# A change to a kernel

A Trainium2 kernel in Tile. Each change is traced through the code before it is run; then its result is given, and at the end why.

## The inputs

From the reference program:

~~~python
D_MODEL = 4096
BATCH = 1
SEQ = 256
DEPTH = 1
N_BRANCHES = 2
POOL_WIDTH = D_MODEL // 2
CONV_WIDTH = D_MODEL // 2
POOL_WINDOWS = (2, 4, 8, 16)
N_POOL_GROUPS = len(POOL_WINDOWS)
POOL_GROUP_DIM = POOL_WIDTH // N_POOL_GROUPS
CONV_K = 3
NORM_EPS = 1e-6
SPLIT_SIZES = (POOL_WIDTH, POOL_WIDTH, CONV_WIDTH, CONV_WIDTH, CONV_WIDTH, CONV_WIDTH,
               N_BRANCHES * D_MODEL)
PROJ_WIDTH = sum(SPLIT_SIZES)
SPLIT_POINTS = tuple(int(v) for v in np.cumsum(SPLIT_SIZES)[:-1])
kernel_name = "hybrid_pool_shortconv_gated_merge"
_drawn_inputs = setup_inputs
def setup_inputs(seed: int = 0) -> dict:
    key = jax.random.key(seed)
    ks = jax.random.split(key, 11)
    d = D_MODEL
    x = jax.random.normal(ks[0], (BATCH, SEQ, d), jnp.float32)
    norm_w = 1.0 + 0.02 * jax.random.normal(ks[1], (DEPTH, d), jnp.float32)
    w_in = jax.random.normal(ks[2], (DEPTH, d, PROJ_WIDTH), jnp.float32) * d ** -0.5
    pool_w = jax.random.normal(ks[3], (DEPTH, N_POOL_GROUPS, POOL_GROUP_DIM, POOL_GROUP_DIM), jnp.float32) * POOL_GROUP_DIM ** -0.5
    pool_scale = 1.0 + 0.1 * jax.random.normal(ks[4], (DEPTH, POOL_WIDTH), jnp.float32)
    conv_w = jax.random.normal(ks[5], (DEPTH, CONV_K, CONV_WIDTH), jnp.float32) * CONV_K ** -0.5
    conv_b = 0.02 * jax.random.normal(ks[6], (DEPTH, CONV_WIDTH), jnp.float32)
    gate_b = 0.02 * jax.random.normal(ks[7], (DEPTH, N_BRANCHES, d), jnp.float32)
    w_branch = jax.random.normal(ks[8], (DEPTH, N_BRANCHES, POOL_WIDTH, d), jnp.float32) * POOL_WIDTH ** -0.5
    w_out = jax.random.normal(ks[9], (DEPTH, d, d), jnp.float32) * d ** -0.5
    final_norm_w = 1.0 + 0.02 * jax.random.normal(ks[10], (d,), jnp.float32)
    return {"x": x, "norm_w": norm_w, "w_in": w_in, "pool_w": pool_w,
            "pool_scale": pool_scale, "conv_w": conv_w, "conv_b": conv_b,
            "gate_b": gate_b, "w_branch": w_branch, "w_out": w_out,
            "final_norm_w": final_norm_w}
def setup_inputs(seed=0):
    import zlib
    import numpy as np
    out = dict(_drawn_inputs(seed))
    spreads = {}
    factors = {'norm_w': 3.857, 'conv_b': 40.237, 'gate_b': 8.0, 'final_norm_w': 8.125, 'pool_scale': 8.0}
    for name, (base, spread) in spreads.items():
        noise = np.random.default_rng([zlib.crc32(name.encode()), seed]).standard_normal(out[name].shape)
        drawn = base * np.exp(spread * noise) if base else spread * noise
        out[name] = __import__('jax').numpy.asarray(drawn.astype(out[name].dtype))
    for name, factor in factors.items():
        out[name] = (out[name] * factor).astype(out[name].dtype)
    return out
~~~

## The kernel

This version passes the check below. Parts that the changes do not touch are left out, as marked.

~~~python
from collections import deque
from contextlib import ExitStack
import concourse.bass as bass
import concourse.tile as tile
from concourse import mybir
from concourse._compat import with_exitstack
from concourse.masks import make_identity
F32 = mybir.dt.float32
F32R = mybir.dt.float32r
BF16 = mybir.dt.bfloat16
AF = mybir.ActivationFunctionType
ALU = mybir.AluOpType
P = 128
T = 256
D = 4096
HALF = D // 2
NU = 1024
NH = 512
EPS = 1e-6
WINDOWS = (2, 4, 8, 16)
KB = 256
ND, NS, NB = 8, 6, 2
CELLS = 15
NRAW = 3
AHEAD = 4
TICK = 6
WARM = 18
TAIL = 3
SIX5 = "PPPPPSPSPSPSPSPS"
FIRST = (0, 1, 8, 2, 9, 3, 10, 11, 4, 12, 13, 5, 14, 6, 15, 7)
OPENED = 12
SIX4 = "PPPPSPSPSPSPSPSP"
SEVEN3 = "PPPSPSPSPSPSPSPS"
EIGHT3 = "PPPSPSPSSPSPSSPS"
EIGHT = "PSPSPSPSPSPSPSPS"
NINE = "PSPSPSPSSPSPSSPS"
NINE_A = "PSPSSPSPSSPSPSPS"
NINE_B = "PSPSPSPSSPSSPSPS"
HOST = "PPPBPPMMPSPSSPSSPSS"
OUT3 = "PSPSPSPSPSPSSPPP"
B0 = "PPPPSSPS"
B1 = "PSPSPSPP"
@with_exitstack
def hybrid_block(ctx: ExitStack, tc: tile.TileContext, x, xc, prm, rows_in, w_in, pool_w, w_branch, w_out, out):
    nc = tc.nc
    xf, of = x[0], out[0]
    gate_b, final_w = rows_in[0:2], rows_in[2]
    pin = tc.keep_in_program_order
    def act(dst, src, func=AF.Copy, **kw):
        return pin(nc.scalar.activation(dst, src, func, **kw))
    def tt(dst, a, b, op):
        return pin(nc.vector.tensor_tensor(out=dst, in0=a, in1=b, op=op))
    def mul(dst, a, b):
        return tt(dst, a, b, ALU.mult)
    def add(dst, a, b):
        return tt(dst, a, b, ALU.add)
    def sub(dst, a, b):
        return tt(dst, a, b, ALU.subtract)
    def stt(dst, a, s, b, op0, op1, **kw):
        return pin(nc.vector.scalar_tensor_tensor(out=dst, in0=a, scalar=s, in1=b, op0=op0, op1=op1, **kw))
    def load(dst, src):
        return pin(nc.sync.dma_start(dst, src))
    def feed(dst, src):
        return pin(nc.scalar.dma_start(dst, src))
    def move(dst, src):
        return pin(nc.gpsimd.dma_start(dst, src))
    def gather(dst, src):
        return pin(nc.gpsimd.dma_start(dst, src, accum_op=ALU.add))
    const = ctx.enter_context(tc.tile_pool(name="const", bufs=1))
    PSUM = bass.MemoryType.PSUM
    psum = ctx.enter_context(tc.tile_pool(name="psum", bufs=1, space=PSUM))
    dram = ctx.enter_context(tc.tile_pool(name="dram", bufs=1, space=bass.MemoryType.DRAM))
    def sb(name, shape, dt=F32):
        return const.tile(shape, dt, name=name)
    arena = sb("arena", [P, (4 * ND + 7 * NS + 8 * (NB - 1)) * KB], F32R)
    ring = sb("ring", [P, CELLS, 2, NH], F32R)
    raw = sb("raw", [P, NRAW, 2 * NU])
    E = sb("E", [P, 2, NU])
    Y = sb("Y", [P, 2, NU])
    sa = sb("sa", [P, 8, P])
    ident = sb("ident", [P, P])
    par = sb("par", [P, 112])
    rin = sb("rin", [P, 3])
    rout = sb("rout", [P, 2])
    ssq = sb("ssq", [P, 2, 4])
    ossq = sb("ossq", [P, 2, 5])
    PE_ = [[psum.tile([P, NH], F32, name=f"sums{t}{n}") for n in range(2)] for t in range(2)]
    PF = [psum.tile([P, NH], F32, name=f"shared{i}") for i in range(4)]
    gates_d = dram.tile([2, 4, P, 2, NU], F32, name="gates_d")
    g_d = dram.tile([2, P, 2, NU], F32, name="g_d")
    y_d = dram.tile([2, 2, P, 4, 2, T], F32, name="y_d")
    m_d = dram.tile([4, P, 4, 2, T], F32, name="m_d")
    o_d = dram.tile([3, P, 2, NU], F32, name="o_d")
    t_d = dram.tile([P, 2, 4, P], F32R, name="t_d")
    xrows = xf.rearrange("(t p) d -> p t d", p=P)
    def norm_col(j):
        return par[:, j:j + 1]
    def tap_col(n, b):
        return par[:, 32 + 16 * n + b:33 + 16 * n + b]
    def bias_col(b):
        return par[:, 80 + b:81 + b]
    def scale_col(b):
        return par[:, 96 + b:97 + b]
    opening = ExitStack()
    ctx.enter_context(opening)
    op = opening.enter_context(tc.tile_pool(name="opening", bufs=1))
    extra = op.tile([P, NS, 2, P], F32R, name="extra")
    bands_open = ExitStack()
    ctx.enter_context(bands_open)
    band_pool = {}
    Q3, Q5, Q6, Q7, A12, A22, A11, A21 = range(8)
    LAST = ("s", NS + NB - 1)
    side = {}
    last_pair = {}
    def open_last(dt):
        stack = ExitStack()
        ctx.enter_context(stack)
        pool = stack.enter_context(tc.tile_pool(name="last", bufs=1, side="right"))
        last_pair.update(stack=stack, tile=pool.tile([P, 8 * KB], dt, name="last_pair"))
    open_last(F32R)
    def place(region):
        kind, i = region
        if kind == "p":
            return 4 * KB * i, 4
        if kind == "y":
            return i[0] * KB, i[1]
        if i < NS:
            return (4 * ND + 7 * i) * KB, 7
        return (4 * ND + 7 * NS + 8 * (i - NS)) * KB, 8
    class Operand:
        def __init__(self, kind, region):
            self.o, room = place(region)
            n = 4 if kind == "P" else room
            self.kind, self.region, self.n = kind, region, n
            self.ready = False
        @property
        def view(self):
            n = self.n
            if self.region == LAST:
                q = last_pair["tile"][:, 0:n * KB]
            else:
                q = arena[:, self.o:self.o + n * KB]
            return q.rearrange("p (a o c) -> p a o c", a=2, o=n)
        def standing(self, k, t):
            i = (0 if self.kind == "P" else 4) + {(1, 0): 0, (1, 1): 1, (0, 0): 2, (0, 1): 3}[k, t]
            if i == self.n:
                e = extra[:, self.region[1]]
                return e[:, 0], e[:, 1]
            return self.view[:, 0, i], self.view[:, 1, i]
        def entry(self, i):
            if self.kind == "P":
                s = side["tile"]
                return (s[:, 0, i], s[:, 1, i]) if i < 4 else (self.view[:, 0, i - 4], self.view[:, 1, i - 4])
            return self.view[:, 0, i], self.view[:, 1, i]
    class Ring:
        def __init__(self):
            self.head, self.live = 0, set()
        def alloc(self, n):
            cells = [(self.head + i) % CELLS for i in range(n)]
            if self.live & set(cells):
                return None
            self.live |= set(cells)
            self.head = (self.head + n) % CELLS
            return cells
        def release(self, cell):
            self.live.remove(cell)
    rg = Ring()
    def runs(cells):
        at = 0
        while at < len(cells):
            n = 1
            while at + n < len(cells) and cells[at + n] == cells[at] + n:
                n += 1
            yield slice(at, at + n), slice(cells[at], cells[at] + n)
            at += n
    def highs(cells, src):
        for i, c in runs(cells):
            act(ring[:, c, 0], src[:, i])
    def lows(cells, src):
        for i, c in runs(cells):
            sub(ring[:, c, 1], src[:, i], ring[:, c, 0].bitcast(F32))
    def high(cell, a=0, b=NH):
        return ring[:, cell, 0, a:b]
    def low(cell, a=0, b=NH):
        return ring[:, cell, 1, a:b]
    def quarters(tile_):
        return tile_.rearrange("p a (b c) -> p (a b) c", c=NH)
    class Step:
        def __init__(self, unit, kind, src=None, op=None, **kw):
            self.unit, self.kind, self.src, self.op = unit, kind, src, op
            self.__dict__.update(kw)
            self.raw = None
            self.prepared = self.halved = False
            self.pre, self.mid = [], []
        def first(self):
            if self.kind == "B":
                return []
            def rounded(cells):
                self.q = self.raw.rearrange("p (i c) -> p i c", i=4)
                self.cells = cells
                if self in steps[:2]:
                    for i in range(4):
                        if self is steps[0] and i == 0:
                            copy(ring[:, cells[0], 0], self.q[:, 0])
                        else:
# ... lines 206 to 209 left out
                else:
                    highs(cells, self.q[:, 0:len(cells)])
            return [(3 if self.kind == "S" else 4, None, rounded)]
        def rest(self):
            if self.kind == "P":
                def rests(_):
                    if self in steps[:2]:
                        for i in range(4):
                            if self is steps[0] and i % 2 == 0:
                                x_low(0, 1 - i // 2)
                            lows(self.cells[i:i + 1], self.q[:, i:i + 1])
                    elif self.halved:
                        for i in (0, 2):
                            lows(self.cells[i:i + 2], self.q[:, i:i + 2])
                    else:
                        lows(self.cells, self.q)
                return [(None, None, rests)] + self.mid
            if self.kind == "S":
                def added(_):
                    q = self.q
                    add(sums[:, 0:2], q[:, 3:4].to_broadcast([P, 2, NH]), q[:, 1:3])
                    lows(self.cells[2:3], q[:, 2:3])
                    add(sums[:, 2], sums[:, 0], q[:, 2])
                    lows(self.cells[0:2], q[:, 0:2])
                    add(sums[:, 3], sums[:, 2], q[:, 0])
                def split(cells):
                    self.sum_cells = cells
                    highs(cells[0:2], sums[:, 0:2])
                    for i in (2, 3):
                        highs(cells[i:i + 1], sums[:, i:i + 1])
                    lows(cells[0:2], sums[:, 0:2])
                    lows(cells[2:4], sums[:, 2:4])
                return [(None, None, added)] + self.mid + [(4, None, split)]
            if self.kind == "B":
                def parts(cells):
                    self.cells = cells
                    highs(cells, quarters(E))
                    lows(cells, quarters(E))
                return [(4, lambda: self.unit.flags.get("base"), parts)]
            def pooled(cells):
                self.pool_cells = cells
                q = quarters(E)[:, 2 * self.g:2 * self.g + 2]
                highs(cells, q)
                lows(cells, q)
            return [(None, None, lambda _: lows(self.cells, self.q)),
                    (2, lambda: self.unit.flags.get(f"pooled{self.g}"), pooled)]
        def groups(self):
            gs = []
            if self is steps[0]:
                for k in (1, 0):
                    for n in (1, 0):
                        cell = self.cells[2 * (1 - k) + 1 - n]
                        h, l = high(cell), low(cell)
                        for i in range(3):
                            for t in range(2):
                                ah, al = self.op.standing(k, t)
                                gs.append([("E", t, n), [((ah, h), (al, h), (ah, l))[i]], ()])
                        gs[-1][2] = [cell]
            elif self.kind == "P":
                for k in (1, 0):
                    for n in reversed(self.halves):
                        cell = self.cells[2 * (1 - k) + 1 - n]
                        for t in self.toks:
                            ah, al = self.op.standing(k, t)
                            gs.append([("E", t, n), [(ah, high(cell)), (ah, low(cell)), (al, high(cell))], ()])
                        if self.final:
                            gs[-1][2] = [cell]
            else:
                d, w = self.cells, self.sum_cells
                prods = {"M1": (A11, d[2], ("F", 0, 0)),
                         "N3": (Q3, d[1], ("E", 0, 0)),
                         "M2": (A12, d[0], ("E", 0, 1)),
                         "N5": (Q5, w[1], ("F", 0, 1)),
                         "N7": (Q7, w[0], ("F", 1, 0)),
                         "N6": (Q6, w[2], ("F", 1, 1)),
                         "N4": (A22, w[3], ("E", 1, 1))}
                order = ("M2", "N3", "N4", "M1", "N7", "N5", "N6") if self.closing else (
                    "M2", "N3", "M1", "N7", "N5", "N6", "N4")
                for nm in order:
                    o, cell, bank = prods[nm]
                    ah, al = self.op.entry(o)
                    mm = [(ah, high(cell)), (ah, low(cell)), (al, high(cell))]
                    gs.append([bank, mm, [cell]])
            return gs
    EB = [("E", t, n) for t in range(2) for n in range(2)]
    FB = [("F", t, n) for t in range(2) for n in range(2)]
    class Join:
        slot, prepared = None, False
    class Unit:
        def __init__(self, name, src, seq, ops, epi, scaled=False, before=None, dst=None):
            self.name, self.scaled, self.before, self.epi, self.dst = name, scaled, before, epi, dst or E
            self.flags = {}
            self.urgent, self.lead = None, 2
            self.pending = deque()
            self.join = Join()
            self.cornered = False
            self.steps = []
            for kind, i in seq:
                self.steps.append(Step(self, kind, src(i), ops[i], toks=(0, 1), halves=(0, 1), final=True,
                                       closing=False))
            self.rotates, self.late = True, False
            self.main = list(self.steps)
            self.main[-1].closing = self.main[-1].kind == "S"
            self.s = any(st.kind == "S" for st in self.steps)
            self.total, self.seen = {}, {}
            for st in self.main:
                if st.kind == "P":
                    for b in EB:
                        self.total[b] = self.total.get(b, 0) + 6
                else:
                    for b in FB + EB:
                        if b != ("E", 1, 0):
                            self.total[b] = self.total.get(b, 0) + 3
        def closed(self, banks):
            return all(self.seen.get(b, 0) == self.total.get(b, 0) for b in banks)
    def bank_of(b):
        kind, t, n = b
        return PF[2 * t + n] if kind == "F" else PE_[t][n]
    def shared(i):
        return PF[i]
    def evacuate(u, t, n):
        kw = dict(scale=rin[:, t:t + 1]) if u.scaled and not u.late else {}
        act(u.dst[:, t, n * NH:(n + 1) * NH], PE_[t][n], **kw)
    CORNER = {("F", 1, 1): 0, ("F", 0, 1): 1, ("F", 0, 0): 2, ("F", 1, 0): 3}
    def copy_corners(u):
        while u.pending and u.join.slot is not None:
            b = u.pending.popleft()
            act(u.join.slot[:, CORNER[b]], bank_of(b))
    def corner_sums(u):
        copy_corners(u)
        if u.cornered or u.pending or u.join.slot is None or not u.closed(FB):
            return
        u.cornered = True
        q = u.join.slot
        add(q[:, 0], q[:, 2], q[:, 0])
        add(q[:, 3], q[:, 0], q[:, 3])
        sub(q[:, 0:2], q[:, 1:2].to_broadcast([P, 2, NH]), q[:, 0::3])
    def combine(u):
        d = u.dst
        if u.s:
# ... lines 350 to 352 left out
            d4 = d.rearrange("p t (n c) -> p t n c", n=2)
            if u.late:
                for t in range(2):
                    gather(d4[:, t], q[:, t])
            elif u.scaled:
                for t in range(2):
                    stt(d4[:, t], q[:, t], rin[:, t:t + 1], d4[:, t], ALU.mult, ALU.add)
            else:
                add(d4, d4, q)
            u.join.prepared = True
        u.flags["base"] = True
        hush[0] = now[0] + (HUSH if u.late else 0)
        quiet[0] = now[0] + QUIET
        if u.urgent:
            u.urgent()
    def corners(d):
        def q(t, n):
            return d[:, t, n * NH:(n + 1) * NH]
        act(q(0, 1), shared(0))
        add(q(1, 0), q(0, 1), shared(3))
        add(q(1, 1), q(1, 0), shared(2))
        sub(d[:, :, 0:NH], shared(1).rearrange("p (o n) -> p o n", o=1).to_broadcast([P, 2, NH]),
            d[:, 1].rearrange("p (n c) -> p n c", n=2))
    def transposes(src, done):
        items = []
        for j in range(4):
            def f(j=j):
                for i in range(2):
                    for t in range(2):
                        c = (2 * j + i) * P
                        pin(nc.tensor.transpose(shared(j)[:, i * T + t * P:i * T + (t + 1) * P],
                                                src[:, t, c:c + P], ident))
                done(j)
            items.append(f)
        return items
    def pairs(items):
        return [lambda a=a, b=b: (a(), b()) for a, b in zip(items[::2], items[1::2])]
    def put(dst, src):
        for k in range(2):
            move(dst[:, :, 1 - k], src.rearrange("p (q k) t -> p q k t", k=2)[:, :, k])
    def chan(tile_):
        return tile_.rearrange("p a n -> p (a n)").rearrange("p (b t) -> p b t", t=T)
    def bankview(j):
        return shared(j).rearrange("p (b t) -> p b t", t=T)
    def gap(n):
        return [None] * n
    units = []
    x_regions = [("p", i) for i in range(ND)] + [("s", i) for i in range(NS + NB)]
    def make_ops(kinds):
        return [Operand(k, r) for k, r in kinds]
    x_ops = make_ops([("P" if r[0] == "p" else "S", r) for r in x_regions])
    y_ops = [make_ops([("P", ("y", (41 * n + 4 * i, 4))) for i in range(5)] +
                      [("S", ("y", (i, 7))) for i in ((61, 68, 75) if n else (34, 20, 27))]) for n in range(2)]
    m_ops = make_ops([("P" if r[0] == "p" else "S", r) for r in x_regions])
    def sequence(text, np_, total, both):
        text = [c for c in text if c in "PS"]
        ns = text.count("S")
        assert len(text) == total
        ss = list(range(np_, np_ + ns))
        ps = list(range(np_)) + list(range(np_ + ns, total))
        assert total - np_ - ns <= both
        return [(c, (ss if c == "S" else ps).pop(0)) for c in text]
    def seq_x(text):
        if text is FIRST:
            return [("P", i) for i in FIRST]
        if text.count("S") > NS + NB:
            ps, ss = list(range(ND - 1)), list(range(ND, ND + NS + NB)) + [ND - 1]
            return [(c, (ss if c == "S" else ps).pop(0)) for c in text]
        return sequence(text, ND, ND + NS + NB, NB)
    def seq_y(text):
        return sequence(text, 8 - text.count("S"), 8, 0)
    def in_unit(name, col, epi, text, **kw):
        units.append(Unit(name, lambda i: w_in[col // NU, i], seq_x(text), x_ops, epi, scaled=True, **kw))
        units[-1].text = text
        return units[-1]
    def side_items():
        i = ND - 1
        def scaled():
            for k in range(2):
                v = sa[:, 6 - 2 * k:8 - 2 * k]
                act(v, v, scale=norm_col(2 * i + k))
        move(sa[:, 4:].rearrange("p o c -> p (o c)"), xc[i])
        return [scaled, None, lambda: sums_s(sa)] + gap(3) + [
            lambda: act(side["tile"][:, 0], sa[:, 0:4]), None,
            lambda: sub(side["tile"][:, 1], sa[:, 0:4], side["tile"][:, 0].bitcast(F32)),
            lambda: move(t_d, side["tile"]), lambda: move(side["tile"], t_d)]
    def silu_y(late):
        def silu(t):
            act(Y[:, t], Y[:, t], AF.Silu, **(dict(scale=rin[:, t:t + 1]) if late else {}))
        return gap(18 if late else 3) + [lambda: silu(0), None, lambda: silu(1)]
    def rescale(d):
        return gap(18) + [lambda: act(d[:, 0], d[:, 0], scale=rin[:, 0:1]), None,
                          lambda: act(d[:, 1], d[:, 1], scale=rin[:, 1:2])]
    def conv_units(c, first):
        base = 2 * HALF + c * NU
        def b_epi(u):
            def copy(j):
                act(chan(Y)[:, 2 * j:2 * j + 2], bankview(j))
            return gap(6) + transposes(E, copy) + [lambda: move(g_d[c], Y)]
        def c_epi(u):
            def copy(j):
                if j == 3:
                    for i in range(4):
                        act(chan(E)[:, 2 * i:2 * i + 2], bankview(i))
            def taps(j):
                v, y = chan(E)[:, 2 * j:2 * j + 2], chan(Y)
                for i in range(2):
                    b = 2 * j + i
                    kb = 8 * c + b
                    act(y[:, b], v[:, i], AF.Identity, scale=tap_col(2, kb), bias=bias_col(kb))
                for s in (1, 2):
                    for i in range(2):
                        b = 2 * j + i
                        kb = 8 * c + b
                        stt(y[:, b, s:], v[:, i, 0:T - s], tap_col(2 - s, kb), y[:, b, s:], ALU.mult, ALU.add)
            items = gap(6) + pairs(transposes(E, copy)) + gap(1)
            for j, n in enumerate((1, 7, 8, 8)):
                items += gap(n) + [lambda j=j: taps(j)]
            return items + [lambda: move(E, g_d[c])] + gap(6) + [lambda: mul(E, E, Y), lambda: put(y_d[1, c], chan(E))]
        u = in_unit(f"cz{c}", base + 3 * HALF, lambda u: silu_y(u.late) + (gap(4) + side_items() if first else []),
                    FIRST if first else SIX4, dst=Y)
        u.rotates, u.late = first, not first
        in_unit(f"cb{c}", base + HALF, b_epi, NINE_B if c else NINE_A).urgent = lambda: mul(E, E, Y)
        u = in_unit(f"cu{c}", base, lambda u: rescale(Y), EIGHT3, dst=Y)
        u.late, u.rotates = True, False
        in_unit(f"cc{c}", base + 2 * HALF, c_epi, NINE_A).urgent = lambda: mul(E, E, Y)
    def pool_units(c):
        u = in_unit(f"pz{c}", HALF + c * NU, lambda u: silu_y(True) + gap(4) + band_items(c), HOST if c else SIX4, dst=Y)
        u.late, u.rotates = True, False
        in_unit(f"pu{c}", c * NU, lambda u: [], EIGHT).urgent = lambda: None
    def band_items(c):
        if c == 0:
            side["stack"].close()
            pool = bands_open.enter_context(tc.tile_pool(name="bands", bufs=1))
            band_pool.update(cnt=pool.tile([P, 2], F32, name="cnt"),
                             bands=pool.tile([P, 2, T], F32R, name="bands"),
                             edge=pool.tile([P, 2, P], F32R, name="edge"),
                             ic=pool.tile([P, 16], F32, name="ic"))
# ... lines 491 to 493 left out
        def scratch(g):
            return sa[:, 4 + 2 * g:6 + 2 * g].rearrange("p o c -> p (o c)")
        def select(q, pattern, base, mult):
            pin(nc.gpsimd.affine_select(out=q, in_=q, pattern=pattern, base=base, channel_multiplier=mult,
                                        compare_op=ALU.is_ge, fill=0.0))
        def trailing():
            for g in range(2):
                w, q = WINDOWS[2 * c + g], scratch(g)[:, 0:P]
                pin(nc.gpsimd.memset(q, 1.0))
                select(q, [[-1, P]], 0, 1)
                select(q, [[1, P]], w - 1, -1)
        def counts():
            for g in range(2):
                pin(nc.vector.tensor_reduce(out=cnt[:, g:g + 1], in_=scratch(g)[:, 0:P], axis=mybir.AxisListType.X,
                                            op=ALU.add))
            pin(nc.vector.tensor_scalar(out=cnt, in0=cnt, scalar1=-1.0, scalar2=None, op0=ALU.mult))
        def leading():
            for g in range(2):
                w, q = WINDOWS[2 * c + g], scratch(g)
                pin(nc.gpsimd.memset(q, 1.0))
                select(q, [[1, T]], 0, -1)
                select(q, [[-1, T]], w - 1, 1)
        def finished():
            for g in range(2):
                w, q = WINDOWS[2 * c + g], scratch(g)
                stt(edge[:, g], ident, -float(w), q[:, 0:P], ALU.mult, ALU.add)
                stt(bands[:, g, 0:P], ident, cnt[:, g:g + 1], q[:, 0:P], ALU.mult, ALU.add)
                pin(nc.vector.tensor_copy(bands[:, g, P:T], q[:, P:T]))
        return [trailing] + gap(4) + [counts, leading] + gap(4) + [finished]
    def band_sums(st):
        c = st.band
# ... lines 525 to 537 left out
        for i in range(2):
            w = WINDOWS[2 * c + i]
            for j in (2 * i, 2 * i + 1):
                act(e[:, 2 * j:2 * j + 2], bankview(j), scale=1.0 / w)
                mul(e[:, 2 * j:2 * j + 2, 0:w - 1], bankview(j)[:, :, 0:w - 1],
                    band_pool["ic"][:, None, 0:w - 1].to_broadcast([P, 2, w - 1]))
            st.unit.flags[f"pooled{i}"] = True
    def mix(st):
        g = st.g
# ... lines 547 to 549 left out
                ab = (k % 2) * T + t * P, (k % 2) * T + (t + 1) * P
                ah, al = high(st.pool_cells[k // 2], *ab), low(st.pool_cells[k // 2], *ab)
                h, l = high(st.cells[k]), low(st.cells[k])
                for i, (a, b) in enumerate(((ah, h), (ah, l), (al, h))):
                    pin(nc.tensor.matmul(o, a, b, start=(k, i) == (0, 0), stop=(k, i) == (3, 2)))
        for q in st.cells + st.pool_cells:
            rg.release(q)
        cs = slice(g * NH, (g + 1) * NH)
        for t in range(2):
            mul(Y[:, t, cs], shared(2 * g + t), Y[:, t, cs])
        if g == 1:
            c = st.c
            def copy(j):
                for i in range(2):
                    b = 2 * j + i
                    act(chan(E)[:, b], bankview(j)[:, i], scale=scale_col(8 * c + b))
            queue.extend(gap(3) + transposes(Y, copy) + [lambda: put(y_d[0, c], chan(E))])
    def gate_unit(n, c):
        def epi(u):
            def bias(t):
                gather(E[:, t], gate_b[n, None, c * NU:(c + 1) * NU].to_broadcast([P, NU]))
            pause = side_items() + gap(3) if (n, c) == (0, 0) else gap(12)
            if (n, c) == (1, 3):
                pause = gap(5) + [lambda: move(Y, gates_d[0, 0])] + gap(6)
            return (rescale(E) if u.late else gap(1)) + [lambda: bias(0), lambda: bias(1)] + pause + [
                lambda: act(E[:, 0], E[:, 0], AF.Sigmoid), None,
                lambda: act(E[:, 1], E[:, 1], AF.Sigmoid), lambda: move(gates_d[n, c], E)]
        text = HOST if (n, c) == (0, 0) else SEVEN3 if (n, c) == (1, 3) else NINE
        u = in_unit(f"g{n}_{c}", 6 * HALF + n * D + c * NU, epi, text)
        u.rotates, u.late = False, (n, c) != (1, 3)
    def spare():
        return last_pair["tile"].rearrange("p (a n) -> p a n", a=2)
    def branch_unit(n, c):
        def epi(u):
            if n == 0:
                return gap(8) + [lambda: mul(Y, E, Y)]
            turned = spare() if c < 3 else Y
            def gated():
                mul(E, E, spare())
                if c == 3:
                    last_pair["stack"].close()
                    open_last(F32R)
                    last_pair["again"] = True
            def copy(j):
                act(chan(turned)[:, 2 * j:2 * j + 2], bankview(j))
            def stored():
                put(m_d[c], chan(turned))
                merged[c] = now[0] + STORED
            return [lambda: move(spare(), gates_d[1, c])] + gap(6) + [gated, lambda: add(E, E, Y), None,
                lambda: c < 3 and move(Y, gates_d[0, c + 1])] + gap(3) + pairs(transposes(E, copy)) + [stored]
        text = B1 if n else B0
        u = Unit(f"b{n}_{c}", lambda i: w_branch[n, c, i], seq_y(text), y_ops[n], epi)
        u.urgent, u.lead, u.rotates = (lambda: None), 3, False
        units.append(u)
    merged = {}
    def out_unit(c):
        cs = slice(c * NU, (c + 1) * NU)
        def start():
            move(Y[:, 0], final_w[None, cs].to_broadcast([P, NU]))
        def epi(u):
            def row(t):
                gather(E[:, t], xrows[:, t, cs])
            def square(t):
                act(Y[:, 1], E[:, t], AF.Square, accum_out=ossq[:, t, c:c + 1])
            return gap(1) + [lambda: row(0), lambda: row(1)] + gap(14) + [
                lambda: square(0), lambda: square(1),
                lambda: mul(E, E, Y[:, 0:1].to_broadcast([P, 2, NU])), lambda: move(o_d[c], E)]
        text = (SIX5, EIGHT, EIGHT, OUT3)[c]
        units.append(Unit(f"o{c}", lambda i: w_out[c, i], seq_x(text), m_ops, epi, before=start))
    def sums_s(st):
        sub(st[:, Q5], st[:, A21], st[:, A22])
        sub(st[:, Q6], st[:, Q5], st[:, A11])
        sub(st[:, Q7], st[:, A11], st[:, A21])
        add(st[:, Q3], st[:, A12], st[:, Q6])
    def copy(dst, src):
        return pin(nc.vector.tensor_copy(dst, src))
    def x_fill(o, st):
        sums_s(st)
        copy(o.view[:, 0], st[:, 0:o.n])
        sub(o.view[:, 1], st[:, 0:o.n], o.view[:, 0].bitcast(F32))
        o.ready = True
    class Fill:
        def __init__(self, o, src, free, ready):
            self.o, self.free, self.ready, self.src = o, free, ready, src
            self.at = self.st = None
            self.phase = self.due = 0
        def fetch(self, st):
            self.at, self.st = now[0], st
            move(st[:, 4:8].rearrange("p o c -> p (o c)"), self.src)
        def advance(self, force):
            o, q = self.o, self.st[:, 0:self.o.n] if self.o.kind == "S" else self.st[:, 4:8]
            if not force and (now[0] < self.due or (self.phase != 1 and now[0] < quiet[0])):
                return False
            if self.phase == 0 and o.kind == "S":
                sums_s(self.st)
                self.phase, self.due = 1, now[0] + 4
            elif self.phase < 2:
                act(o.view[:, 0], q)
                self.phase, self.due = 2, now[0] + 1
            else:
                sub(o.view[:, 1], q, o.view[:, 0].bitcast(F32))
                o.ready = True
                fills.remove(self)
            return True
    stages = [sa]
    fills = deque()
    now, quiet, hush = [0], [0], [0]
    LANDING, STORED, QUIET, HUSH = 8, 7, 5, 14
    def pop_fill(force=None):
        now[0] += 1
        for f in list(fills):
            if f.at is not None and f.free() and (now[0] >= f.at + LANDING or f.o is force):
                if f.advance(f.o is force):
                    break
        used = [f.st for f in fills if f.at is not None]
        nxt = next((f for f in fills if f.at is None), None)
        if nxt is None or not nxt.ready() or now[0] < hush[0]:
            return
        st = next((q for q in stages if not any(q is u for u in used)), None)
        if st is not None:
            nxt.fetch(st)
    conv_units(0, True)
# ... lines 672 to 674 left out
    for c_ in range(4):
        for n_ in range(2):
            gate_unit(n_, c_)
    last_x = units[-1]
    for c in range(4):
        branch_unit(0, c)
# ... lines 681 to 683 left out
    def insert(u, c, owner):
        ms = [Step(owner, "M", pool_w[2 * c + g], g=g, c=c) for g in range(2)]
        main = list(u.main)
        u.steps = [Step(owner, "B", band=c) if k == "B" else ms.pop(0) if k == "M" else main.pop(0)
                   for k in u.text]
# ... lines 689 to 691 left out
    steps = [s for u in units for s in u.steps]
# ... lines 693 to 699 left out
    def freed(o):
        if o.region == LAST:
            return lambda: "again" in last_pair
        return lambda: all(p.left == 0 for p in o.prev)
    warm = op.tile([P, 2 * P], BF16, name="warm")
# ... lines 705 to 709 left out
    def rstd_of(q, r, name):
        a = q.shape[1]
        m = sb(f"{name}_m", [P, a])
        s = sb(f"{name}_s", [P, a])
        pin(nc.vector.tensor_reduce(out=m, in_=q, axis=mybir.AxisListType.X, op=ALU.add))
        pin(nc.vector.tensor_scalar(out=m, in0=m, scalar1=1.0 / D, scalar2=EPS, op0=ALU.mult, op1=ALU.add))
        act(s, m, AF.Sqrt)
        pin(nc.vector.reciprocal(out=r, in_=s))
        mul(m, m, r)
        stt(m, m, -0.5, r, ALU.mult, ALU.mult)
        stt(r, m, 1.5, r, ALU.add, ALU.mult)
    def fetch_rows(c):
        (move if c else load)(E, xrows[:, :, c * NU:(c + 1) * NU])
    def square(c):
        q = E
        act(q[:, 0], q[:, 0], AF.Square, accum_out=ssq[:, 0, c:c + 1])
        stt(q[:, 1], q[:, 1], 1.0, q[:, 1], ALU.mult, ALU.mult, accum_out=ssq[:, 1, c:c + 1])
    first_order = FIRST
    xt = Y.rearrange("p a n -> p (a n)").rearrange("p (s o c) -> p s o c", s=4, c=P)
    def fetch_x(j):
        q, src = xt[:, j % 4].rearrange("p o c -> p (o c)"), xc[first_order[j]]
        if j:
            load(q, src)
        else:
            load(q[:, 0:2 * P], src[:, 0:2 * P])
            feed(q[:, 2 * P:], src[:, 2 * P:])
    staged = [j for j in range(16) if x_ops[first_order[j]].kind == "S"]
    def x_low(j, k):
        i, s = first_order[j], slice(2 - 2 * k, 4 - 2 * k)
        o = x_ops[i]
        stt(o.view[:, 1, s], xt[:, j % 4, s], norm_col(2 * i + k), o.view[:, 0, s].bitcast(F32),
            ALU.mult, ALU.subtract)
    def x_direct(j):
        i = first_order[j]
        o, q = x_ops[i], xt[:, j % 4]
        for k in (1, 0):
            s = slice(2 - 2 * k, 4 - 2 * k)
            act(o.view[:, 0, s], q[:, s], scale=norm_col(2 * i + k))
        if j:
            for k in (1, 0):
                x_low(j, k)
        o.ready = True
    def x_scale(j):
        i = first_order[j]
        q = xt[:, j % 4]
        for k in range(2):
            act(sa[:, 6 - 2 * k:8 - 2 * k], q[:, 2 - 2 * k:4 - 2 * k], scale=norm_col(2 * i + k))
    def x_sums(j):
        o = x_ops[first_order[j]]
        x_fill(o, sa)
        if o.n == 7:
            e = extra[:, o.region[1]]
            copy(e[:, 0], sa[:, A21])
            sub(e[:, 1], sa[:, A21], e[:, 0].bitcast(F32))
    def item(fn, *args):
        return (None, None, lambda _: fn(*args))
    def before(i, fn, *args):
        steps[i].pre.append(item(fn, *args))
# ... lines 768 to 775 left out
    def root():
        rstd_of(ssq, rin[:, 0:2], "rin")
        pin(nc.vector.tensor_scalar(out=rin[:, 2:3], in0=rin[:, 1:2], scalar1=-1.0, scalar2=None, op0=ALU.mult))
# ... lines 779 to 791 left out
    work = deque()
    def lay(i, items):
        work.extend((i, size, guard, fn) for size, guard, fn in items)
    def done(i):
        steps[i].prepared = True
# ... lines 797 to 832 left out
    def flush():
        while queue:
            f = queue.popleft()
            if f:
                f()
    def tick():
        if queue:
            f = queue.popleft()
            if f:
                f()
        pop_fill()
    def multiply(u, st, group):
        b, mm, release = group
        ps = bank_of(b)
        for lhs, rhs in mm:
            n = u.seen.get(b, 0)
            pin(nc.tensor.matmul(ps, lhs, rhs, start=n == 0, stop=n == u.total[b] - 1))
            u.seen[b] = n + 1
        for part in release:
            rg.release(part)
        state["mm"] += len(mm)
    def after_group(u, b, st, hold=False):
        if u is not last:
            if b in u.total and u.closed([b]) and b not in u.flags:
                u.flags[b] = True
                if b[0] == "E":
                    evacuate(u, b[1], b[2])
                else:
                    u.pending.append(b)
        if u.s and u is not last:
            corner_sums(u)
        while state["mm"] >= TICK:
            state["mm"] -= TICK
            tick()
        state["limit"] = state["now"] + min(AHEAD, state["now"] + 1)
        if u.urgent and st is u.steps[-1]:
            state["limit"] = state["now"] + u.lead
        if not hold:
            pump()
    fetch_x(0)
    act(ssq[:, 0, 0:1], ident[:, 0:1])
    pump()
    def room(o):
        return range(o.o, o.o + place(o.region)[1] * KB, KB)
    holders = {c: o for o in x_ops for c in room(o)}
    for ops in (y_ops[0], y_ops[1], m_ops):
        for o in ops:
            o.prev = [holders[c] for c in room(o) if c in holders]
        for o in ops:
            holders.update((c, o) for c in room(o))
    def queue_fills():
        for n in range(2):
            for i in [s.op for s in names[f"b{n}_0"].main]:
                j = y_ops[n].index(i)
                fills.append(Fill(i, y_d[n, j // 4][:, j % 4].rearrange("p k t -> p (k t)"), freed(i),
                                  lambda: True))
        for o in [s.op for s in names["o0"].main]:
            j = m_ops.index(o)
            c = j // 4
            fills.append(Fill(o, m_d[c][:, j % 4].rearrange("p k t -> p (k t)"), freed(o),
                              lambda c=c: c in merged and now[0] >= merged[c]))
    def run_step(u, st):
        if st.kind in "BM":
            (band_sums if st.kind == "B" else mix)(st)
            state["mm"] += 10 if st.kind == "B" else 24
            after_group(u, None, st)
            return
        while not st.op.ready:
            pop_fill(st.op)
        gs = st.groups()
        for i, g in enumerate(gs):
            multiply(u, st, g)
            if i == len(gs) - 1:
                st.op.left -= 1
            after_group(u, g[0], st, st is u.steps[-1] and st.kind == "P" and 3 <= i < len(gs) - 1)
    def open_side():
        stack = ExitStack()
        ctx.enter_context(stack)
        pool = stack.enter_context(tc.tile_pool(name="side", bufs=1))
        side.update(stack=stack, tile=pool.tile([P, 2, 4, P], F32R, name="side"))
    for u in units:
        if u.name == "b0_0":
            last_pair["stack"].close()
            open_last(F32)
        if not u.rotates:
            u.join.slot = quarters(Y if u.name[0] == "g" else spare() if u.name[0] == "b" else E)
        if u is names["g1_0"]:
            bands_open.close()
            open_side()
        if u is last_x:
            side["stack"].close()
            more = ctx.enter_context(tc.tile_pool(name="more", bufs=1))
            stages.append(more.tile([P, 8, P], F32, name="sb"))
            queue_fills()
        if u is last:
            break
        for st in u.steps:
            assert st.prepared, (u.name, st.kind)
            run_step(u, st)
            state["now"] += 1
            if state["now"] == OPENED:
                opening.close()
                sums = ctx.enter_context(tc.tile_pool(name="parts", bufs=1)).tile([P, 4, NH], F32, name="parts")
                open_side()
            pump()
            if u.before and st is u.steps[len(u.steps) * 3 // 4]:
                flush()
                u.before()
        flush()
        combine(u)
        queue.extend(u.epi(u))
        pump()
    parked = {}
    def unpark(c):
        i = len(loaded) + c
        parked[c] = raw[:, i % NRAW].rearrange("p (t n) -> p t n", t=2)
        load(parked[c], o_d[c])
    lead = last.steps[:-TAIL]
    combined = False
    for st in lead:
        assert st.prepared, (last.name, st.kind)
        run_step(last, st)
        state["now"] += 1
        pump()
        if st is lead[len(lead) // 2]:
            flush()
            last.before()
        if not combined and last.closed(FB):
            combined = True
            flush()
            rest = sums.rearrange("p (t a) n -> p t (a n)", t=2)
            move(rest, xrows[:, :, 3 * NU:])
            corners(E)
            root_ = sb("root", [P, 1])
            queue.extend([None] * 4 + [lambda: add(E, E, rest), lambda: act(root_, rin[:, 0:1], AF.Sqrt)])
    flush()
    for c in range(3):
        unpark(c)
    def finish_half(t, n):
        cs = slice(n * NH, (n + 1) * NH)
        add(E[:, t, cs], PE_[t][n], E[:, t, cs])
        act(sa[:, 4 * n:4 * n + 4].rearrange("p o c -> p (o c)"), E[:, t, cs], AF.Square,
            accum_out=ossq[:, t, 3 + n:4 + n])
        mul(rest[:, t, cs], E[:, t, cs], Y[:, 0, cs])
    def finish(t):
        r = rout[:, t:t + 1]
        rstd_of(ossq[:, t:t + 1], r, f"rout{t}")
        for c in range(4):
            v = rest[:, t] if c == 3 else parked[c][:, t]
            if c == 1:
                act(v, v, scale=r)
            else:
                pin(nc.vector.tensor_scalar(out=v, in0=v, scalar1=r, scalar2=None, op0=ALU.mult))
# ... lines 986 to 989 left out
    for t in range(2):
        for ns in ((0, 1),) if t == 0 else ((0,), (1,)):
            for st in tail:
                st.toks, st.halves, st.final = (t,), ns, t == 1
                while not st.op.ready:
                    pop_fill(st.op)
                for g in st.groups():
                    multiply(last, st, g)
            for n in ns:
                finish_half(t, n)
        finish(t)
def kernel(**inputs):
    import numpy as _np
    import concourse.bacc as _bacc
    import concourse.tile as _tile
    from concourse import mybir as _mybir
    from concourse.bass_utils import run_bass_kernel_spmd as _run
    def pairs_of(w):
        k, n = w.shape
        return w.reshape(k // 256, 2, 128, n // 1024, 2, 512)[:, ::-1, :, :, ::-1].transpose(3, 0, 2, 1, 4, 5).reshape(
            n // 1024, k // 256, 128, 2048)
    def channels(a):
        return a.reshape(-1, 128).T
    i = {k: _np.asarray(v) for k, v in inputs.items()}
    x = i["x"]
    data = {
# ... lines 1016 to 1026 left out
    for name, a in data.items():
        a = _np.ascontiguousarray(a)
        arrays[f"in_{name}_dram"] = a
        args.append(nc.dram_tensor(f"in_{name}_dram", a.shape, _mybir.dt.from_np(a.dtype), kind="ExternalInput").ap())
    args.append(nc.dram_tensor("out_0_dram", (1, 256, 4096), _mybir.dt.float32, kind="ExternalOutput").ap())
# ... lines 1032 to 1036 left out
~~~

## The check

Each version is built for the chip and then run in the instruction-level simulator with its race detector on. The run must end, and the outputs must be finite and agree with the reference within bounds. A version can fail by a data race, a semaphore race, a deadlock, NaN or inf, wrong values, a read of memory that it has not written, or a refusal by the build. The simulator fills memory that was never written with NaN and refuses most reads of bytes that still belong to an earlier tile. Tile gives a tile its slot at its first write; tiles of one tag take their slots in the order in which the code first writes them, while other ready work may be reordered; a deadlock over slots is found when the kernel is built.

## Change 1, to the kernel above

~~~diff
--- before.py
+++ after.py
@@ -433,9 +433,9 @@
                 act(v, v, scale=norm_col(2 * i + k))
         move(sa[:, 4:].rearrange("p o c -> p (o c)"), xc[i])
         return [scaled, None, lambda: sums_s(sa)] + gap(3) + [
-            lambda: act(side["tile"][:, 0], sa[:, 0:4]), None,
+            lambda: act(Y[:, 0, 0:4*P].bitcast(F32R), sa[:, 0:4].rearrange('p o c -> p (o c)')), None,
             lambda: sub(side["tile"][:, 1], sa[:, 0:4], side["tile"][:, 0].bitcast(F32)),
-            lambda: move(t_d, side["tile"]), lambda: move(side["tile"], t_d)]
+            lambda: move(t_d[:, 0].rearrange('p o c -> p (o c)'), Y[:, 0, 0:4*P].bitcast(F32R)), lambda: move(side["tile"], t_d)]
     def silu_y(late):
         def silu(t):
             act(Y[:, t], Y[:, t], AF.Silu, **(dict(scale=rin[:, t:t + 1]) if late else {}))
~~~

### Trace

1. The diff has one hunk, in `side_items`, altering two of its queue items.
 - The `act` item: its destination moves from `side["tile"][:, 0]` to `Y[:, 0, 0:4*P].bitcast(F32R)`. The source is still `sa[:, 0:4]`, flattened to [128, 512].
 - The first `move`: previously all of `side["tile"]` went to `t_d`. Now `Y[:, 0, 0:512]` goes to `t_d[:, 0]`. The `sub` between them and the final `move(side["tile"], t_d)` are unchanged.
 - Touched: SBUF tiles `Y`, `sa` and `side` [P, 2, 4, P], and the DRAM tile `t_d` [P, 2, 4, P]. No PSUM, no tag and no pool size changes.

2. Shapes and legality of the new `act`. `Y[:, 0, 0:512]` is [128, 512]; `sa[:, 0:4]` is [128, 4, 128], flattened by `p o c -> p (o c)` to [128, 512]. They match. ScalarE writing SBUF as a 4-byte type is ordinary. `F32R` and `F32` have the same size, so the bitcast keeps 2048 bytes per partition. This operand closes.

3. Legality of the new `move`. `t_d[:, 0]` is [P, 4, P], flattened to [P, 512]; the source is [P, 512]. `move` is `nc.gpsimd.dma_start`. The Trainium skill's DMA page says that a float32r destination counts as a cast, which only the GpSimd-issued path may do. The issuer is GpSimd, so this closes.

4. When do the items first run? `cz0` is the first unit, with text `FIRST`: 16 steps. Its epilogue is `silu_y(u.late) + gap(4) + side_items()`, queued after the unit's last step. `open_side()` runs when `state["now"] == OPENED`, which is 12, so the `side` tile object exists by then, from a fresh pool. Its pool is closed only in `band_items(0)`, long after. Scope closes.

5. Who writes `side["tile"][:, 0]` before the `sub` reads it? The queue order of the first run is: `move` into `sa[:, 4:]` (issued as `side_items` is called), `scaled`, `sums_s(sa)`, the `act`, then
 `sub(side["tile"][:, 1], sa[:, 0:4], side["tile"][:, 0].bitcast(F32))`.
 Before the change the `act` put the rounded high part into plane 0. Now that `act` fills `Y`. The other printed writer of plane 0 is `move(side["tile"], t_d)`, which comes two items after the `sub`. `entry` only reads the tile. So on the first trip plane 0, 4 x 128 x 4 = 2048 bytes per partition, has no writer before the `sub`.

6. Could those bytes hold something valid from elsewhere? The tile takes its slot at its first write, and that first write is now this `sub`, which writes only plane 1. Whatever lies under plane 0 is either never-written memory, hence NaN, or the bytes of an earlier tile such as `extra`, `warm` or some other former occupant, whose read is refused. Neither is the high part that the `sub` needs. The question of step 5 is followed to a failure: a read of unowned bytes.

7. Next item: does `t_d` get plane 1? The new `move` writes only `t_d[:, 0]`. No printed line writes `t_d[:, 1]`. The following `move(side["tile"], t_d)` reads both planes, so 2048 bytes per partition of DRAM are read unwritten, and they overwrite plane 1 of `side`. This is a second read of unwritten memory, later than the first.

8. `Y` itself: is it live then? `cz0` has `dst=Y`; `silu_y` has just left silu(z) there, and `cb0`'s `urgent` does `mul(E, E, Y)` later. The new `act` overwrites 512 columns of token half 0 with operand values, so `cb0`'s product for those columns would be wrong. This is a third fault, of values.

9. Ordering of the new accesses. The `act` follows the silu on ScalarE and the DMA reads `Y` after it; both are tracked tile accesses, and Tile generates the semaphores. No unordered pair appears, and no wait is removed from a hand-made chain.

10. The second use, after `g0_0`, runs once `open_side()` at `g1_0` has made a new `side` tile. Its plane 0 is again first touched by the `sub`, so the fault repeats.

11. Ranking. The read of `side` plane 0 at the `sub` is certain on every schedule and comes first; the `t_d[:, 1]` read follows, then the damaged `Y`. NaN would only be the consequence of the first read if that read were let through. The forecast is a failure by reading memory never written or still another tile's.

Verdict before the run: it reads memory that it has not written, or goes out of bounds (chance of passing: 2 in 100).

### Result

The version read memory that it had not written, or went out of bounds.

~~~text
RuntimeError: Attempt to read data for sbuf tensor side_628 (id: 22) accessed memory that's uninitialized
~~~

## Trying a fix

Steps 5 and 6 found this: `side_628` is the tile `side`, whose plane 0 the `sub` reads with no writer since the `act` left it. Steps 7 and 8 name the two faults behind it. The repair must supply the `sub` operand, `t_d[:, 1]` and a dead staging place: `sa[:, 4:8]`, free after `sums_s`.

~~~diff
--- before.py
+++ after.py
@@ -434,7 +434,8 @@
         move(sa[:, 4:].rearrange("p o c -> p (o c)"), xc[i])
         return [scaled, None, lambda: sums_s(sa)] + gap(3) + [
-            lambda: act(Y[:, 0, 0:4*P].bitcast(F32R), sa[:, 0:4].rearrange('p o c -> p (o c)')), None,
-            lambda: sub(side["tile"][:, 1], sa[:, 0:4], side["tile"][:, 0].bitcast(F32)),
-            lambda: move(t_d[:, 0].rearrange('p o c -> p (o c)'), Y[:, 0, 0:4*P].bitcast(F32R)), lambda: move(side["tile"], t_d)]
+            lambda: act(sa[:, 4:8].bitcast(F32R), sa[:, 0:4]), None,
+            lambda: sub(side["tile"][:, 1], sa[:, 0:4], sa[:, 4:8]),
+            lambda: (move(t_d[:, 0], sa[:, 4:8].bitcast(F32R)), move(t_d[:, 1], side["tile"][:, 1])),
+            lambda: move(side["tile"], t_d)]
     def silu_y(late):
         def silu(t):
~~~

The `sub` now reads the rounded high part where the `act` put it, both planes of `t_d` are written before `move(side["tile"], t_d)`, and `Y` keeps its silu. The high part still bypasses `side` on its way to `t_d`. The new risks are one more DMA per use and a longer hold on `sa[:, 4:8]`. Both are tracked by Tile, and the later writers of `sa` in print come well after, so a pass is likely. Chance of passing: 90 in 100.

The patched version passed the check.

The run confirms that the `sub`, both planes of `t_d` and the values of `Y` are in order together; it did not test the three mends apart, and the patched version was not run on a chip. The patch cures the fault. It gives up `Y` as the staging place, issues one more DMA per use, and holds `sa[:, 4:8]` until its store to `t_d` has read it. Keeping the `act` into `side["tile"][:, 0]` as well would also have fed the `sub`.

## Why change 1 failed

The rule is the check's own: a version can fail by a read of memory that it has not written. Before the change, the `act` into plane 0 of `side` stood ahead of the `sub` in the queue and wrote all that the `sub` reads there; it also made the whole-tile store into `t_d` complete.

A chip would be harmed too (not run). The `sub` would take leftover bytes, `t_d[:, 1]` would be copied into plane 1 without any printed writer, and `Y` would lose silu values in 512 columns.

The trace in hindsight. Step 5 decided it and holds: plane 0 loses its only writer ahead of the `sub`. Step 6 left open whether plane 0 would count as never written or as an earlier tile's; the message says uninitialized. The message reports neither the second fault (`t_d[:, 1]` unwritten) nor the third (`Y` overwritten); the `act` into `Y` stands before the `sub`, but the product that it would damage comes after it. The patched version has neither, since `t_d[:, 1]` gets its own store and the `act` writes `sa[:, 4:8]`. The former occupants named in step 6 were a guess that carried no weight.

To carry over. When a change redirects the write of one plane of a tile to another buffer, look for every later line that still reads that plane under the old name, for every plane of a bounce buffer that is read back whole, and for what the new buffer still holds for a later reader.
